# A change to a kernel

A Trainium2 kernel in Tile. Each change is traced through the code before it is run; then its result is given, and at the end why.

## The inputs

From the reference program:

~~~python
D_MODEL = 2048
BATCH = 1
SEQ = 256
DEPTH = 2
EXPAND = 2
D_INNER = EXPAND * D_MODEL
CONV_K = 4
EPS = 1e-6
LRU_WIDTH = D_INNER // 2
LRU_BLOCKS = 16
LRU_BLOCK = LRU_WIDTH // LRU_BLOCKS
LRU_C = 8.0
MLSTM_WIDTH = D_INNER - LRU_WIDTH
MLSTM_HEADS = 4
MLSTM_DV = MLSTM_WIDTH // MLSTM_HEADS
MLSTM_DQK = MLSTM_DV // 2
MLSTM_CHUNK = 64
MLSTM_GATE_IN = MLSTM_HEADS * (2 * MLSTM_DQK + MLSTM_DV)
EVEN_IN = LRU_WIDTH + MLSTM_WIDTH + D_INNER
SSD_HEADDIM = 64
SSD_HEADS = D_INNER // SSD_HEADDIM
SSD_GROUPS = 8
SSD_HPG = SSD_HEADS // SSD_GROUPS
SSD_STATE = 128
SSD_CHUNK = 128
SSD_CONV_DIM = D_INNER + 2 * SSD_GROUPS * SSD_STATE
SSD_IN = D_INNER + SSD_CONV_DIM + SSD_HEADS
N_EVEN = (DEPTH + 1) // 2
N_ODD = DEPTH // 2
HEAD_DIM = 128
ATTN_WIDTH = D_MODEL // 2
N_Q_HEADS = ATTN_WIDTH // HEAD_DIM
N_KV_HEADS = max(1, N_Q_HEADS // 4)
GQA_GROUP = N_Q_HEADS // N_KV_HEADS
KV_WIDTH = N_KV_HEADS * HEAD_DIM
WINDOW = 128
BLOCK = 128
GMLP_HEAD_DIM = 128
CHUNK = 128
def setup_inputs(seed=0):
    out = dict(first_inputs(seed))
    for name, value in second_inputs(seed + 1).items():
        if name != "x":
            out[name + "_2"] = value
    return out
def setup_inputs(seed=0):
    import zlib
    import numpy as np
    out = dict(_drawn_inputs(seed))
    spreads = {}
    factors = {'e_lru_ba': 8.0,
     'e_lru_bx': 8.0,
     'e_conv_m_b': 6.547,
     'e_m_norm': 3.795,
     'norm1_g_2': 3.575,
     'q_norm_g_2': 8.0,
     'k_norm_g_2': 8.0,
     'sink_2': 8.0,
     'sgu_ln_g_2': 8.0,
     'sgu_ln_b_2': 8.0,
     'b_s_2': 7.673,
     'attn_out_g_2': 5.511,
     'sgu_out_g_2': 6.337,
     'norm2_g_2': 5.491,
     'conv_b_2': 8.0}
    for name, (base, spread) in spreads.items():
        noise = np.random.default_rng([zlib.crc32(name.encode()), seed]).standard_normal(out[name].shape)
        drawn = base * np.exp(spread * noise) if base else spread * noise
        out[name] = __import__('jax').numpy.asarray(drawn.astype(out[name].dtype))
    for name, factor in factors.items():
        out[name] = (out[name] * factor).astype(out[name].dtype)
    return out
~~~

## The kernel

This version passes the check below. Parts that the changes do not touch are left out, as marked.

~~~python
from contextlib import ExitStack
import numpy as np
import concourse.bass as bass
import concourse.tile as tile
from concourse import mybir
from concourse._compat import with_exitstack
from concourse.masks import make_identity
F32 = mybir.dt.float32
F32R = mybir.dt.float32r
AF = mybir.ActivationFunctionType
ALU = mybir.AluOpType
AX = mybir.AxisListType
# ... lines 13 to 17 left out
_WIDTHS = [
    ("e_norm", 16), ("cmw", 64), ("cmb", 16), ("wif", 256), ("bif", 8), ("clw", 64), ("clb", 16),
    ("lba", 16), ("lbx", 16), ("lam", 16), ("mnorm", 16), ("o_norm", 16), ("cw", 192), ("cb", 48),
# ... lines 21 to 27 left out
COL = {}
# ... lines 29 to 33 left out
FIRST = COL["wif"][0]
# ... lines 35 to 37 left out
def tile_kernel(ctx: ExitStack, tc: tile.TileContext, d: dict, out, stop_after=None):
    nc = tc.nc
    V, A, G, PE = nc.vector, nc.scalar, nc.gpsimd, nc.tensor
# ... lines 41 to 44 left out
    g2p = ctx.enter_context(tc.tile_pool(name="g2p", bufs=26))
    smp = ctx.enter_context(tc.tile_pool(name="smp", bufs=2))
    psm = ctx.enter_context(tc.tile_pool(name="psm", bufs=2, space=bass.MemoryType.PSUM))
    psa = ctx.enter_context(tc.tile_pool(name="psa", bufs=4, space=bass.MemoryType.PSUM))
# ... lines 49 to 55 stand in the diff
    ones = const.tile([128, 256], F32, name="ones")
    V.memset(ones, 1.0)
    mhalf = const.tile([128, 8], F32, name="mhalf")
    V.memset(mhalf, -0.5)
    def col(name, i, n=1):
        o, w = COL[name]
        return pc[:, o + i : o + i + n]
    def kt(name, dtype=F32R):
        return ktp.tile([128, 4, 2, 256], dtype, tag="kt", name=name)
    def g2(shape, name, dtype=F32):
        return g2p.tile(shape, dtype, tag="g2", name=name)
# ... lines 67 to 69 left out
        return psa.tile(shape, F32, tag="aux", name=name)
    def main_ps():
        return psm.tile([128, 2, 512], F32, tag="mm", name="mm")
    def hi_lo(hi, lo, src):
# ... lines 74 to 88 stand in the diff
        for j in range(0, nk, per):
            h = hlp.tile([128, 1024], F32R, tag="h", name="h")
            l = hlp.tile([128, 1024], F32R, tag="l", name="l")
            hi_lo(h, l, raw[:, j * n : (j + per) * n])
            for i in range(per):
                yield h[:, i * n : i * n + n], l[:, i * n : i * n + n]
    def fm_stream(w, b, c0, nc_):
        for a in range(0, nc_, 2):
# ... lines 97 to 104 left out
            tick()
    def tm_stream(w, b, nu):
        for u in range(nu):
            raw = rawp.tile([128, 2048], F32, tag="raw", name="raw")
            nc.sync.dma_start(out=raw, in_=w[b, u])
            for j, (h, l) in enumerate(split(raw, 4, 512)):
# ... lines 111 to 117 stand in the diff
        for k, h, l in ks:
            x = part(xt, k)
            for f in range(2):
                fs = slice(f * 128, f * 128 + 128)
                PE.matmul(ps[:, f], h[:, fs], x.rearrange("p a t -> p (a t)"), start=(k == 0),
                          stop=False, skip_group_check=True)
                PE.matmul(ps[:, f, 0:256], l[:, fs], x[:, 0], start=False, stop=(k == nk - 1),
                          skip_group_check=True)
        return ps
    def fm_block(w, b, xt, c0=0, nc_=4):
        return fm_mul(fm_stream(w, b, c0, nc_), 4 * nc_, xt)
    def tm_mul(ks, nk, xt):
        ps = main_ps()
        for k, h, l in ks:
            x = part(xt, k)
            for n, (xi, w) in enumerate(((0, h), (0, l), (1, h))):
                for t in range(2):
                    PE.matmul(ps[:, t], x[:, xi, t * 128 : t * 128 + 128], w,
                              start=(k == 0 and n == 0), stop=(k == nk - 1 and n == 2))
        return ps
    def tm_block(w, b, xt, nu=4):
        return tm_mul(tm_stream(w, b, nu), 4 * nu, xt)
    def rsqrt_of(dst, src, scale):
        n = src.shape[-1]
        G.tensor_scalar(dst, src, scale, EPS, ALU.mult, ALU.add)
        G.tensor_tensor(out=dst, in0=dst, in1=mhalf[:, :n], op=ALU.pow)
    def square_sum(src, acc):
        junk = g2(list(src.shape), "junk")
        A.activation(out=junk, in_=src, func=AF.Square, accum_out=acc)
# ... lines 147 to 153 stand in the diff
                V.tensor_scalar(diag[:, t * 128 : t * 128 + 128], ident, self.r[:, t : t + 1], None,
                                ALU.mult)
            yield
            p = aux([128, 256], "rbp")
            PE.matmul(p, ones[:, 0:128], diag, start=True, stop=True)
# ... lines 159 to 175 stand in the diff
            if i:
                G.tensor_tensor(out=acc, in0=acc, in1=sq, op=ALU.add)
        def block(self, i):
            x = xres[:, 2 * i : 2 * i + 2]
            if self.final:
                self.squares(x, self.acc1, i)
                for f in range(2):
                    V.tensor_scalar(x[:, f], x[:, f], col(self.final, 2 * i + f), None, ALU.mult)
            self.squares(x, self.acc, i)
            if i % 2 == 0:
                self.xt[i // 2] = kt(f"xt{i // 2}")
            for f in range(2):
                g = col(self.gain, 2 * i + f)
                hi, lo = (self.xt[i // 2][:, 2 * (i % 2) + f, a] for a in range(2))
# ... lines 190 to 199 stand in the diff
                p = aux([128, 2], "nsp")
                for t in range(2):
                    for f in range(2):
                        PE.matmul(p[:, t : t + 1], acc[:, f, t * 128 : t * 128 + 128], ones[:, 0:1],
# ... lines 204 to 209 left out
            if self.final:
                ss1 = sums(self.acc1, "nsum1")
                rsqrt_of(s1.r, ss1, 1.0 / DM)
                G.tensor_tensor(out=ss, in0=ss, in1=s1.r, op=ALU.mult)
                G.tensor_tensor(out=ss, in0=ss, in1=s1.r, op=ALU.mult)
                rsqrt_of(s.r, ss, 1.0 / DM)
                G.tensor_tensor(out=s.r, in0=s.r, in1=s1.r, op=ALU.mult)
                yield from s.spread()
                yield from s1.spread()
                for i in range(4):
                    yield
                    x = xres[:, 4 * i : 4 * i + 4]
                    V.tensor_tensor(out=x, in0=x, in1=s1.wide(4), op=ALU.mult)
            else:
                rsqrt_of(s.r, ss, 1.0 / DM)
                yield from s.spread()
    def add_block(ps, i):
        x = xres[:, 2 * i : 2 * i + 2]
        for a in range(2):
            V.tensor_tensor(out=x, in0=x, in1=ps[:, :, a * 256 : a * 256 + 256], op=ALU.add)
    def project(w, xt, c0, nc_, after=None):
        for i in range(8):
            add_block(fm_block(w, i, xt, c0, nc_), i)
            if after is not None:
# ... lines 234 to 249 left out
    def evac(dst, ps, s):
        A.activation(out=dst, in_=ps[:, :, 256:512], func=AF.Copy)
        V.tensor_tensor(out=dst, in0=ps[:, :, 0:256], in1=dst, op=ALU.add)
        V.tensor_tensor(out=dst, in0=dst, in1=s.wide(2), op=ALU.mult)
    def causal_in(ps, s, name):
        u = g2([128, 2, 259], name)
        G.memset(u[:, :, 0:3], 0.0)
        evac(u[:, :, 3:259], ps, s)
        return u
    def causal_conv(u, wname, bname, f0, nf, name):
        o = g2([128, 2, 256], name)
        for f in range(2):
            w = lambda tap: col(wname, tap * nf + f0 + f)
            A.activation(out=o[:, f], in_=u[:, f, 3:259], func=AF.Identity,
                         scale=w(3), bias=col(bname, f0 + f))
            for tap in range(3):
                V.scalar_tensor_tensor(
                    out=o[:, f], in0=u[:, f, tap : tap + 256], scalar=w(tap), in1=o[:, f],
                    op0=ALU.mult, op1=ALU.add,
                )
        return o
    def log1p_exp(out, x, np_):
        e = g2([128, 256], "l1pe")[:np_, : x.shape[-1]]
        w = g2([128, 256], "l1pw")[:np_, : x.shape[-1]]
        A.activation(out=e, in_=x, func=AF.Exp)
        V.tensor_scalar(w, e, 1.0, None, ALU.add)
        A.activation(out=out, in_=w, func=AF.Ln)
        V.scalar_tensor_tensor(out=e, in0=w, scalar=-1.0, in1=e, op0=ALU.add, op1=ALU.subtract)
        V.reciprocal(w, w)
        V.tensor_tensor(out=e, in0=e, in1=w, op=ALU.mult)
        V.tensor_tensor(out=out, in0=out, in1=e, op=ALU.subtract)
    def layer_even(xt, s, nxt):
        w_f, w_t, w_out = d["e_in_f"], d["e_in_t"], d["e_w_out"]
        wif = pc[:, COL["wif"][0] : COL["wif"][0] + 256].rearrange("p (c g) -> p c g", g=8)
# ... lines 284 to 290 stand in the diff
            if i == 0:
                xms.append(kt(f"xmhl{j}"))
                xcs.append(kt(f"xmchl{j}"))
            xm, xc = xms[j], xcs[j]
            u = causal_in(ps, s, f"xm{j}")
# ... lines 296 to 299 left out
        def head_qk(j, i):
            dst, scale = ((qs, 1.0), (ks, 1.0 / 16.0))[i]
            ps = fm_block(d["e_qk"], 2 * j + i, [xcs[j]], 0, 1)
            o = g2([128, 2, 256], f"qk{i}{j}")
            A.activation(out=o, in_=ps[:, :, 256:512], func=AF.Copy, scale=scale)
            V.scalar_tensor_tensor(out=o, in0=ps[:, :, 0:256], scalar=scale, in1=o,
# ... lines 306 to 312 stand in the diff
                    "p (h t c) -> p h t c", h=2, t=2))
            pv = tm_block(d["e_vo"], 2 * j, [xms[j]], 1)
            for t in range(2):
                A.activation(out=vs[-1][:, j % 2, t], in_=pv[:, t], func=AF.Copy)
            po = tm_block(d["e_vo"], 2 * j + 1, [xms[j]], 1)
            o = [g2([128, 512], f"og{j}") for _ in range(2)]
            for t in range(2):
                A.activation(out=o[t], in_=po[:, t], func=AF.Sigmoid)
            og.append(o)
        def head_gates(j):
            v = vs[j // 2][:, j % 2]
            vt = [None, None]
            for q in range(2):
                yield
                vt[q] = g2([128, 2, 256], f"vt{j}")
                p = aux([128, 2, 256], "vtp")
                for f in range(2):
                    for t in range(2):
                        PE.transpose(
                            p[:, f, t * 128 : t * 128 + 128],
                            v[:, t, (2 * q + f) * 128 : (2 * q + f + 1) * 128], ident,
                        )
                V.tensor_copy(out=vt[q], in_=p)
            yield
            pg = aux([128, 2, 8], "pg")
            chunks = [(qs[j][:, 0], 2 * j), (qs[j][:, 1], 2 * j + 1), (ks[j][:, 0], 8 + 2 * j),
                      (ks[j][:, 1], 9 + 2 * j)]
            chunks += [(vt[f // 2][:, f % 2], 16 + 4 * j + f) for f in range(4)]
            for t in range(2):
                for n, (a, c_) in enumerate(chunks):
                    PE.matmul(pg[:, t], a[:, t * 128 : t * 128 + 128], wif[:, c_],
                              start=(n == 0 and t == 0), stop=(n == 7), skip_group_check=True)
            V.tensor_tensor(out=gsum, in0=gsum, in1=pg, op=ALU.add)
        hs = sm([128, 2, 4], "mhs", bufs=1)
        def core():
# ... lines 348 to 350 left out
            for i in range(2):
                for t in range(2):
                    PE.transpose(pr[0:4, i, t * 128 : t * 128 + 128], gsum[:, t, 4 * i : 4 * i + 4],
# ... lines 354 to 359 left out
            log1p_exp(gc, tmp, 4)
# ... lines 361 to 363 left out
            V.tensor_tensor_scan(out=gc, data0=on, data1=tmp, initial=0.0, op0=ALU.mult, op1=ALU.add)
            V.tensor_tensor(out=av, in0=ig, in1=gc, op=ALU.subtract)
            V.tensor_tensor_scan(out=mx, data0=on, data1=av, initial=0.0, op0=ALU.mult, op1=ALU.max)
            V.tensor_tensor(out=tmp, in0=gc, in1=mx, op=ALU.add)
# ... lines 368 to 371 left out
            for _ in range(4):
# ... lines 373 to 382 left out
            def weigh(h):
                q, k = qs[h], ks[h]
                pm = aux([128, 256], "pmb")
                PE.matmul(pm, sel[:, h], mx, start=True, stop=True)
                w = g2([128, 384], "mw")
                V.tensor_scalar(w[:, 0:256], pm, cols[:, 0, 0, h : h + 1], 0.0, ALU.subtract, ALU.max)
                V.tensor_scalar(w[:, 256:384], pm[:, 128:256], cols[:, 0, 1, h : h + 1], 0.0,
                                ALU.subtract, ALU.max)
                A.activation(out=w, in_=w, func=AF.Exp, scale=-1.0)
                for c0 in (0, 256):
                    G.affine_select(out=w[:, c0 : c0 + 128], in_=w[:, c0 : c0 + 128],
                                    pattern=[[1, 128]], compare_op=ALU.is_ge, fill=0.0, base=0,
                                    channel_multiplier=-1)
                sc = aux([128, 384], "msc")
                for c in range(2):
                    PE.matmul(sc[:, 0:256], k[:, c, 0:128], q[:, c], start=(c == 0), stop=(c == 1),
                              skip_group_check=True)
                for c in range(2):
                    PE.matmul(sc[:, 256:384], k[:, c, 128:256], q[:, c, 128:256], start=False,
                              stop=(c == 1), skip_group_check=True)
                V.tensor_tensor(out=w, in0=sc, in1=w, op=ALU.mult)
                return w
            def attend(h, w):
                v = vs[h // 2][:, h % 2]
                pd = aux([128, 2], "pd")
                for i, c0 in ((0, 0), (1, 128), (1, 256)):
                    PE.matmul(pd[:, i : i + 1], w[:, c0 : c0 + 128], ones[:, 0:1], start=(c0 == 0),
                              stop=(c0 != 128), skip_group_check=True)
                en = cols[:, 1, :, h]
                V.scalar_tensor_tensor(out=den[:, :, h], in0=pd, scalar=-1.0, in1=en,
                                       op0=ALU.mult, op1=ALU.max)
                V.tensor_tensor(out=den[:, :, h], in0=pd, in1=den[:, :, h], op=ALU.max)
                for t in range(2):
                    pn = aux([128, 512], "pnum")
                    if t == 0:
                        PE.matmul(pn, w[:, 0:128], v[:, 0], start=True, stop=True)
                    else:
                        PE.matmul(pn, w[:, 128:256], v[:, 0], start=True, stop=False)
                        PE.matmul(pn, w[:, 256:384], v[:, 1], start=False, stop=True)
                    square_sum(pn, msq[:, t, h : h + 1])
                    V.tensor_tensor(out=og[h][t], in0=pn, in1=og[h][t], op=ALU.mult)
            w = weigh(0)
            for h in range(4):
                yield
                nxt_w = weigh(h + 1) if h < 3 else None
                attend(h, w)
# ... lines 429 to 431 left out
            G.tensor_tensor(out=hs, in0=den, in1=den, op=ALU.mult)
            G.tensor_tensor(out=hs, in0=hs, in1=msq, op=ALU.mult)
            hf, df = (x.rearrange("p t h -> p (t h)") for x in (hs, den))
            rsqrt_of(hf, hf, 1.0 / 512.0)
            G.tensor_tensor(out=hf, in0=hf, in1=df, op=ALU.mult)
        c8 = sm([128, 16], "c8", bufs=1)
        t8 = sm([128, 16], "t8", bufs=1)
        lam = col("lam", 0, 16)
        V.scalar_tensor_tensor(out=t8, in0=lam, scalar=-1.0, in1=lam, op0=ALU.mult, op1=ALU.min)
        log1p_exp(c8, t8, 128)
        V.tensor_scalar(t8, lam, -1.0, 0.0, ALU.mult, ALU.max)
        V.tensor_tensor(out=c8, in0=c8, in1=t8, op=ALU.add)
        V.tensor_scalar(c8, c8, 8.0, None, ALU.mult)
        yl = [None] * 4
        def lru_x(b):
            wg = g2([128, 2, 2, 128], "wg")
            nc.sync.dma_start(out=wg, in_=d["lru_w"][b])
# ... lines 449 to 455 stand in the diff
                gx = g2([128, 2, 256], "gx")
                for i, (g_, bn) in enumerate(((ga, "lba"), (gx, "lbx"))):
                    p = aux([128, 2, 256], "pgate")
                    for f in range(2):
                        PE.matmul(p[:, f], wg[:, i, f], xc[:, f], start=True, stop=True)
                    for f in range(2):
                        A.activation(out=g_[:, f], in_=p[:, f], func=AF.Sigmoid,
                                     bias=col(bn, 2 * b + f))
                for f in range(2):
                    V.tensor_scalar(ga[:, f], ga[:, f], c8[:, 2 * b + f : 2 * b + f + 1], None, ALU.mult)
# ... lines 466 to 471 left out
                V.scalar_tensor_tensor(out=th, in0=sq, scalar=1.0, in1=th, op0=ALU.add, op1=ALU.mult)
                A.activation(out=th, in_=th, func=AF.Sqrt)
                V.tensor_tensor(out=gx, in0=gx, in1=th, op=ALU.mult)
# ... lines 475 to 488 stand in the diff
            y = yl[b // 2][:, 2 * (b % 2) : 2 * (b % 2) + 2]
            hi_lo(y[:, :, 0], y[:, :, 1], zz)
        for i, ps in enumerate([head_in(0, i) for i in range(2)]):
            head_x(0, i, ps)
        for j in range(4):
            head_vo(j)
            for i in range(2 if j < 3 else 0):
                head_x(j + 1, i, head_in(j + 1, i))
                head_qk(j, i)
        prev = lru_x(0)
        head_qk(3, 0)
# ... lines 500 to 518 stand in the diff
                z = g2([128, 512], "zm")
                A.activation(out=z, in_=pz[:, t], func=AF.Silu, scale=s.of(t))
# ... lines 521 to 527 stand in the diff
        w_f, w_t, w_out = d["o_in_f"], d["o_in_t"], d["o_w_out"]
        bcs = []
        def state_in(b, ps=None):
            u = causal_in(ps or fm_block(w_f, 16 + b, xt), s, f"bc{b}")
            o = causal_conv(u, "cw", "cb", 32 + 2 * b, 48, f"bcc{b}")
            A.activation(out=o, in_=o, func=AF.Silu)
            bcs.append(o)
        first = [fm_block(w_f, 16 + b, xt) for b in range(2)]
        for b in range(2):
            state_in(b, first[b])
# ... lines 538 to 540 left out
        for j in range(2):
# ... lines 542 to 545 left out
            for k in range(8):
                kk = 8 * j + k
                x = part(xt, kk)
                hk, lk = (w[:, k].rearrange("p a b -> p (a b)") for w in (h, l))
                PE.matmul(pdt, hk, x.rearrange("p a t -> p (a t)"), start=(kk == 0), stop=False,
                          skip_group_check=True)
                PE.matmul(pdt[:, 0:256], lk, x[:, 0], start=False, stop=(kk == 15),
                          skip_group_check=True)
        dtt, csb = g2([128, 2, 256], "dtt"), g2([128, 256], "csb")
# ... lines 555 to 561 stand in the diff
        log1p_exp(cs, tmp, 128)
        V.scalar_tensor_tensor(out=dt, in0=dt, scalar=0.0, in1=cs, op0=ALU.max, op1=ALU.add)
        ea = sm([128, 1], "ea", bufs=1)
        A.activation(out=ea, in_=col("alog", 0), func=AF.Exp)
        V.tensor_scalar(tmp, dt, ea, -1.0, ALU.mult, ALU.mult)
        for c in range(2):
            sl = slice(c * 128, c * 128 + 128)
            V.tensor_tensor_scan(out=cs[:, sl], data0=ones[:, sl], data1=tmp[:, sl], initial=0.0,
                                 op0=ALU.mult, op1=ALU.add)
        csx = sm([128, 256], "csx", dtype=F32R, bufs=1)
        A.activation(out=csx, in_=cs, func=AF.Copy)
        V.tensor_tensor(out=csx[64:128], in0=cs[64:128], in1=csx[64:128].bitcast(F32), op=ALU.subtract)
        idd = sm([128, 64], "idd", dtype=F32R, bufs=1)
        V.tensor_tensor(out=idd, in0=ident[:, 0:64], in1=ident[:, 64:128], op=ALU.add)
# ... lines 576 to 580 left out
        def columns():
            for _ in range(5):
                yield
            pt = aux([128, 6, 64], "pdtt")
# ... lines 585 to 591 stand in the diff
            res = []
            for i in range(2):
                u = causal_in(fm_block(w_f, 2 * g + i, xt), s, f"xs{g}")
                xs = causal_conv(u, "cw", "cb", 4 * g + 2 * i, 48, f"xsc{g}")
                A.activation(out=xs, in_=xs, func=AF.Silu)
                res.append(xs)
# ... lines 598 to 609 stand in the diff
                    PE.transpose(p[:, f * 128 : f * 128 + 128],
                                 xs[f // 2][:, f % 2, t * 128 : t * 128 + 128], ident)
                V.tensor_tensor(out=e8(xdt[t]), in0=e8(p), in1=bc(dtT[:, t, hs_], 64), op=ALU.mult)
                V.tensor_tensor(out=e8(yy[t]), in0=e8(p), in1=bc(col("dskip", 8 * g, 8), 64),
# ... lines 614 to 624 left out
            for i in range(4):
                if i % 2 == 0:
                    yield
                dq = g2([128, 2, 2, 128], f"dd{g}_{i}")
# ... lines 629 to 647 left out
                dd.append(dq)
            yield
            for t in range(2):
# ... lines 651 to 654 left out
                              skip_group_check=True)
                V.tensor_tensor(out=yy[t], in0=yy[t], in1=p, op=ALU.add)
            p = aux([128, 512], "pyo")
# ... lines 658 to 696 stand in the diff
        project(w_out, ys[2], 6, 2, nxt.block)
    def rope_tables_for(g_row, cs_t, name):
        gb = sm([128, 128], "gb", bufs=1)
# ... lines 700 to 708 left out
    def head_norm_rope(src, nh, tables, t, r, r2, scale):
        cg, sg = tables
        n = nh * 128
        raw = g2([128, 512], "hraw")[:, :n]
        A.activation(out=raw, in_=src, func=AF.Copy)
        sq = g2([128, 512], "hsq")[:, :n]
        G.tensor_tensor(out=sq, in0=raw, in1=raw, op=ALU.mult)
        ms = sm([128, 4], "hms")[:, :nh]
        h3 = lambda a: a.rearrange("p (h c) -> p h c", h=nh)
        V.tensor_reduce(out=ms, in_=h3(sq), axis=AX.X, op=ALU.add)
        G.tensor_scalar(ms, ms, r2[:, t : t + 1], EPS, ALU.mult, ALU.add)
        G.tensor_tensor(out=ms, in0=ms, in1=mhalf[:, :nh], op=ALU.pow)
        G.tensor_scalar(ms, ms, r[:, t : t + 1], scale, ALU.mult, ALU.mult)
        V.tensor_tensor(out=h3(raw), in0=h3(raw), in1=bc(ms, 128), op=ALU.mult)
        for a, b in ((0, 64), (64, 0)):
            G.tensor_tensor(out=h3(sq)[:, :, a : a + 64], in0=h3(raw)[:, :, b : b + 64],
                            in1=sg[:, t, a : a + 64].unsqueeze(1).to_broadcast([128, nh, 64]),
                            op=ALU.mult)
        V.tensor_tensor(out=h3(raw), in0=h3(raw),
                        in1=cg[:, t].unsqueeze(1).to_broadcast([128, nh, 128]), op=ALU.mult)
        V.tensor_tensor(out=raw, in0=raw, in1=sq, op=ALU.add)
        return raw
# ... lines 731 to 735 left out
    def layer_mix(l, xt, s, nxt):
        w_in, w_o = d[f"w_in_{l}"], d[f"w_o_{l}"]
        L = f"_{l}"
# ... lines 739 to 741 left out
        tq = rope_tables_for(d["q_norm_g"][l], cs_t, "rq")
        lngb = [[g2([128, 512], f"ln{n}{i}") for i in range(2)] for n in "gb"]
        for n, tiles in zip("gb", lngb):
            for i in range(2):
                nc.sync.dma_start(
                    out=tiles[i],
                    in_=d[f"sgu_ln_{n}"][l, i * 512 : i * 512 + 512].partition_broadcast(128))
        wsT = [g2([128, 4, 128], f"wsT{q}") for q in range(2)]
        def spatial_weights():
            for q in range(2):
                wraw = g2([128, 4, 128], "wsraw")
                nc.sync.dma_start(out=wraw, in_=d["w_s"][l, :, 4 * q : 4 * q + 4])
                yield
                p = aux([128, 4, 128], "wsp")
# ... lines 756 to 762 stand in the diff
        at = at.rearrange("p a b c -> p (a b c)").rearrange("p (h t c) -> p h t c", h=2, t=2)
        ssa = sm([128, 2, 2], "ssa")
        def turn_k(raws):
            yield
            yield
# ... lines 768 to 775 stand in the diff
                for i in range(4):
                    PE.transpose(p[:, i], raws[t][:, i * 128 : i * 128 + 128], ident)
                for i in range(2):
# ... lines 779 to 786 stand in the diff
                sc = []
                for i in range(2):
                    z = g2([128, 2, 256], "s")
                    p = aux([128, 2, 256], "sp")
                    for e in range(2):
                        PE.matmul(p[:, e], qT[i][:, e, t * 128 : t * 128 + 128], kT[:, hk],
# ... lines 793 to 803 left out
                    sc.append(z)
# ... lines 805 to 808 left out
                for e in range(4):
                    z = sc[e // 2][:, e % 2]
                    A.activation(out=z, in_=z, func=AF.Exp, bias=m[:, e : e + 1],
# ... lines 812 to 819 stand in the diff
                    for e in range(4):
# ... lines 821 to 827 stand in the diff
                        PE.matmul(po[:, e], pT[kc][:, e], vv[:, kc, hk * 128 : hk * 128 + 128],
                                  start=(e == 0 and kc == 0), stop=(kc == 1), skip_group_check=True)
# ... lines 830 to 840 stand in the diff
            for hk in range(2):
# ... lines 842 to 860 stand in the diff
        raws = []
# ... lines 862 to 872 stand in the diff
            ps = tm_block(w_in, 5 + i, xt)
            for t in range(2):
                A.activation(out=vn[:, t, i * 512 : i * 512 + 512], in_=ps[:, t],
# ... lines 876 to 878 left out
        V.tensor_reduce(out=mu, in_=sv, axis=AX.X, op=ALU.add)
# ... lines 880 to 886 left out
        V.tensor_reduce(out=rv, in_=sv2, axis=AX.X, op=ALU.add)
        rsqrt_of(rv, rv, 1.0 / 1024.0)
        for t in range(2):
            for i in range(2):
                f = vn[:, t, i * 512 : i * 512 + 512]
# ... lines 892 to 898 stand in the diff
            for t in range(2):
                yield
                for q in range(2):
                    p = aux([128, 4, 128], "fp")
                    for h in range(4):
                        hh = 4 * q + h
                        PE.matmul(p[:, h], wsT[q][:, h], vn[:, t, hh * 128 : hh * 128 + 128],
                                  start=(h == 0), stop=True, skip_group_check=True)
# ... lines 907 to 914 stand in the diff
            zs = []
            for t in range(2):
# ... lines 917 to 923 stand in the diff
                square_sum(f, ssg[:, t, i : i + 1])
        rs = sm([128, 2], "rs")
        V.tensor_reduce(out=rs, in_=ssg, axis=AX.X, op=ALU.add)
        rsqrt_of(rs, rs, 1.0 / 1024.0)
        def sgu_out(i):
            for t in range(2):
# ... lines 930 to 942 stand in the diff
        w_up, w_down = d[f"w_up_{l}"], d[f"w_down_{l}"]
        L = f"_{l}"
        hts = []
        def half(b, ps):
            u = g2([128, 2, 258], "fu")
            G.memset(u[:, :, 0::257], 0.0)
            evac(u[:, :, 1:257], ps, s)
            o = g2([128, 2, 256], "fo")
            for f in range(2):
                w = lambda tap: col("fw" + L, tap * 88 + 2 * b + f)
                A.activation(out=o[:, f], in_=u[:, f, 1:257], func=AF.Identity,
                             scale=w(1), bias=col("fb" + L, 2 * b + f))
                for tap in (0, 2):
                    V.scalar_tensor_tensor(
                        out=o[:, f], in0=u[:, f, tap : tap + 256], scalar=w(tap), in1=o[:, f],
                        op0=ALU.mult, op1=ALU.add,
                    )
            return o
        def pair(b):
# ... lines 962 to 970 left out
            hts.append(h)
# ... lines 972 to 983 left out
    def store(i):
        nc.sync.dma_start(out=out[:, 2 * i : 2 * i + 2], in_=xres[:, 2 * i : 2 * i + 2])
    def done(stage):
        if stop_after != stage:
            return False
        drain()
        for i in range(8):
# ... lines 991 to 1019 stand in the diff
    k, n = w.shape
    return np.ascontiguousarray(
        w.reshape(k // 512, 4, 128, n // 256, 256).transpose(3, 0, 2, 1, 4)
# ... lines 1023 to 1028 left out
def pack(a):
# ... lines 1030 to 1036 left out
    for name, key in (
        ("e_norm", "e_norm"), ("clb", "e_conv_l_b"), ("lba", "e_lru_ba"), ("lbx", "e_lru_bx"),
        ("lam", "e_lru_lam"), ("cmb", "e_conv_m_b"), ("o_norm", "o_norm"), ("cb", "o_conv_b"),
# ... lines 1040 to 1049 left out
    put("bif", np.broadcast_to(a["e_b_if"], (128, 8)))
# ... lines 1051 to 1068 left out
def host_arrays(inputs):
    a = {k: np.asarray(v) for k, v in inputs.items()}
    res = {
        "pc": pack(a),
# ... lines 1073 to 1110 left out
def kernel(**inputs):
    from concourse.bass_utils import run_bass_kernel_spmd
# ... lines 1113 to 1116 left out
~~~

## The check

Each version is built for the chip and then run in the instruction-level simulator with its race detector on. The run must end, and the outputs must be finite and agree with the reference within bounds. A version can fail by a data race, a semaphore race, a deadlock, NaN or inf, wrong values, a read of memory that it has not written, or a refusal by the build. The simulator fills memory that was never written with NaN and refuses most reads of bytes that still belong to an earlier tile. Tile gives a tile its slot at its first write; tiles of one tag take their slots in the order in which the code first writes them, while other ready work may be reordered; a deadlock over slots is found when the kernel is built. The race detector takes semaphore waits and drains, with what follows from them, as order. Queue order serves between TensorE's matmuls and transposes, except in the row-tile case below; on another engine it does not order a compute instruction's write after an earlier compute instruction's read, whatever the distance. It also counts as data races, when nothing orders them, two engines on one PSUM bank and 32-partition quadrant, reads included; two matmuls from different row tiles of one tiling mode into one bank and quadrant; and two Pool instructions in which different Q7 cores both read or both write the same 16 partitions, the cores being counted from each operand's start partition. A wait on an engine's compute instruction covers its earlier compute instructions. Most reads of SBUF or PSUM bytes last written under another tensor's name are refused, padding included.

## Change 1, to the kernel above

~~~diff
--- before.py
+++ after.py
@@ -49,7 +49,7 @@
     pc = const.tile([128, NCOL], F32, name="pc")
     nc.sync.dma_start(out=pc[:, :FIRST], in_=d["pc"][:, :FIRST])
     xres = const.tile([128, 16, S], F32, name="xres")
-    for i in range(4):
+    def load_x(i):
         nc.sync.dma_start(out=xres[:, 4 * i : 4 * i + 4], in_=d["xT"][:, 4 * i : 4 * i + 4])
     ident = const.tile([128, 128], F32, name="ident")
     make_identity(nc, ident)
@@ -74,15 +74,30 @@
         A.activation(out=hi, in_=src, func=AF.Copy)
         V.tensor_tensor(out=lo, in0=src, in1=hi.bitcast(F32), op=ALU.subtract)
     tasks = []
+    class Task:
+        def __init__(self, steps):
+            self.steps, self.over = steps, False
+            tasks.append(self)
+        def step(self):
+            if not self.over and next(self.steps, tasks) is tasks:
+                self.over = True
+                tasks.remove(self)
+        def finish(self):
+            while not self.over:
+                self.step()
+    class Parts:
+        def __init__(self, n):
+            self.tiles, self.tasks = [None] * n, [None] * n
+        def make(self, i, steps):
+            self.tasks[i] = Task(self.run(i, steps))
+        def run(self, i, steps):
+            yield from steps
+            assert self.tiles[i] is not None
     def tick():
         for g in list(tasks):
-            if next(g, tasks) is tasks:
-                tasks.remove(g)
+            g.step()
     def drain():
         while tasks:
-            tick()
-    def ensure(ready):
-        while not ready():
             tick()
     def split(raw, nk, n):
         per = 1024 // n
@@ -111,7 +126,14 @@
                 yield 4 * u + j, h, l
             tick()
     def part(xt, k):
-        ensure(lambda: xt[k // 4] is not None)
+        if isinstance(xt, Norm):
+            while xt.n <= k:
+                xt.task.step()
+            xt = xt.xt
+        elif isinstance(xt, Parts):
+            if xt.tiles[k // 4] is None:
+                xt.tasks[k // 4].finish()
+            xt = xt.tiles
         return xt[k // 4][:, k % 4]
     def fm_mul(ks, nk, xt):
         ps = main_ps()
@@ -147,7 +169,10 @@
     class Scale:
         def __init__(self, name):
             self.r, self.rb = sm([128, 2], name + "r"), sm([128, 256], name + "rb")
-            self.ready = False
+            self.ready, self.task = False, None
+        def ensure(self):
+            while not self.ready:
+                self.task.step()
         def spread(self):
             diag = g2([128, 256], "diag")
             for t in range(2):
@@ -159,17 +184,17 @@
             V.tensor_copy(out=self.rb, in_=p)
             self.ready = True
         def wide(self, n):
-            ensure(lambda: self.ready)
+            self.ensure()
             return self.rb.unsqueeze(1).to_broadcast([128, n, 256])
         def of(self, t):
-            ensure(lambda: self.ready)
+            self.ensure()
             return self.r[:, t : t + 1]
     class Norm:
         def __init__(self, gain, final=None):
             self.gain, self.final = gain, final
             self.acc = g2([128, 2, 256], "nacc")
             self.acc1 = g2([128, 2, 256], "nacc1") if final else None
-            self.xt = [None] * 4
+            self.xt, self.n, self.task = [None] * 4, 0, None
         def squares(self, x, acc, i):
             sq = g2([128, 2, 256], "nsq") if i else acc
             A.activation(out=sq, in_=x, func=AF.Square)
@@ -190,10 +215,16 @@
                 A.activation(out=hi, in_=x[:, f], func=AF.Copy, scale=g)
                 V.scalar_tensor_tensor(out=lo, in0=x[:, f], scalar=g, in1=hi.bitcast(F32),
                                        op0=ALU.mult, op1=ALU.subtract)
-        def finish(self):
+            self.n = 2 * i + 2
+        def finish(self, before=()):
             s = Scale("n")
             s1 = Scale("f") if self.final else None
-            tasks.append(self.steps(s, s1))
+            def run():
+                yield from before
+                yield from self.steps(s, s1)
+            self.task = s.task = Task(run())
+            if s1:
+                s1.task = s.task
             return s
         def steps(self, s, s1):
             def sums(acc, name):
@@ -284,7 +315,7 @@
         gsum = sm([128, 2, 8], "gsum", bufs=1)
         for t in range(2):
             V.tensor_copy(out=gsum[:, t], in_=col("bif", 0, 8))
-        qs, ks, og, vs, xms, xcs = [], [], [], [], [], []
+        qs, ks, og, vs, xms, xcs, gates = [], [], [], [], [], [], []
         def head_in(j, i):
             return fm_block(w_f, 8 + 2 * j + i, xt)
         def head_x(j, i, ps):
@@ -306,7 +337,7 @@
                                    op0=ALU.mult, op1=ALU.add)
             dst.append(o)
             if i:
-                tasks.append(head_gates(j))
+                gates.append(Task(head_gates(j)))
         def head_vo(j):
             if j % 2 == 0:
                 vs.append(kt(f"v{j}", F32).rearrange("p a b c -> p (a b c)").rearrange(
@@ -449,7 +480,6 @@
             u = causal_in(fm_block(w_f, b, xt), s, f"xl{b}")
             xc = causal_conv(u, "clw", "clb", 2 * b, 16, f"xlc{b}")
             hh = g2([128, 2, 256], f"lh{b}")
-            over = []
             def steps():
                 yield
                 ga = g2([128, 2, 256], "ga")
@@ -475,14 +505,12 @@
                 for f in range(2):
                     V.tensor_tensor_scan(out=hh[:, f], data0=ga[:, f], data1=gx[:, f],
                                          initial=0.0, op0=ALU.mult, op1=ALU.add)
-                over.append(True)
-            tasks.append(steps())
-            return hh, over
-        def lru_z(b, hh, over):
+            return hh, Task(steps())
+        def lru_z(b, hh, task):
             zz = g2([128, 2, 256], f"zl{b}")
             evac(zz, fm_block(w_f, 16 + b, xt), s)
             A.activation(out=zz, in_=zz, func=AF.Silu)
-            ensure(lambda: over)
+            task.finish()
             V.tensor_tensor(out=zz, in0=zz, in1=hh, op=ALU.mult)
             if b % 2 == 0:
                 yl[b // 2] = kt(f"yl{b}")
@@ -500,19 +528,20 @@
         head_qk(3, 1)
         for b in range(8):
             if b == 1:
-                drain()
-                tasks.append(core())
+                for g in gates:
+                    g.finish()
+                core_task = Task(core())
             cur = lru_x(b + 1) if b < 7 else None
             lru_z(b, *prev)
             prev = cur
-        drain()
-        ym = [None] * 4
+        core_task.finish()
+        ym = Parts(4)
         def mix_m(j):
             yield
             y = kt(f"ym{j}")
             yield from to_feature(y, lambda t, f: og[j][t][:, f * 128 : f * 128 + 128],
                                   lambda f: col("mnorm", 4 * j + f))
-            ym[j] = y
+            ym.tiles[j] = y
         for j in range(4):
             pz = tm_block(w_t, j, xt)
             for t in range(2):
@@ -521,7 +550,7 @@
                 V.scalar_tensor_tensor(out=og[j][t], in0=og[j][t], scalar=hs[:, t, j : j + 1],
                                        in1=z, op0=ALU.mult, op1=ALU.mult)
         for i in range(4):
-            tasks.append(mix_m(i))
+            ym.make(i, mix_m(i))
         project(w_out, yl, 0, 4)
         project(w_out, ym, 4, 4, nxt.block)
     def layer_odd(xt, s, nxt):
@@ -555,7 +584,7 @@
         dt, tmp, cs = dtt[:, 0], dtt[:, 1], csb
         A.activation(out=dt, in_=pdt[:, 256:512], func=AF.Copy)
         V.tensor_tensor(out=dt, in0=pdt[:, 0:256], in1=dt, op=ALU.add)
-        ensure(lambda: s.ready)
+        s.ensure()
         V.tensor_tensor(out=dt, in0=dt, in1=s.rb, op=ALU.mult)
         V.tensor_scalar(dt, dt, col("dtb", 0), None, ALU.add)
         V.scalar_tensor_tensor(out=tmp, in0=dt, scalar=-1.0, in1=dt, op0=ALU.mult, op1=ALU.min)
@@ -585,7 +614,7 @@
             for i, (a, c) in enumerate(((dt, 0), (dt, 1), (cs, 0), (cs, 1), (tmp, 0), (tmp, 1))):
                 PE.transpose(pt[:, i], a[0:64, c * 128 : c * 128 + 128], ident[0:64, 0:64])
             V.tensor_copy(out=tt, in_=pt)
-        tasks.append(columns())
+        columns_task = Task(columns())
         for b in range(2, 8):
             state_in(b)
         def group_x(g):
@@ -598,12 +627,12 @@
             xss.append(res)
         def e8(a):
             return a.rearrange("p (e c) -> p e c", e=8)
-        def scan_steps(g, done):
+        def scan_steps(g, yy):
             hs_ = slice(8 * g, 8 * g + 8)
             xs = xss[g]
             yield
             xdt = [g2([128, 512], f"xdt{g}") for _ in range(2)]
-            yy = [g2([128, 512], f"yy{g}") for _ in range(2)]
+            yy += [g2([128, 512], f"yy{g}") for _ in range(2)]
             for t in range(2):
                 p = aux([128, 512], "xstp")
                 for f in range(4):
@@ -658,39 +687,39 @@
             PE.matmul(p, cb[:, 1], xdec, start=True, stop=True)
             V.tensor_tensor(out=e8(xdec), in0=e8(p), in1=bc(ecT[:, hs_], 64), op=ALU.mult)
             V.tensor_tensor(out=yy[1], in0=yy[1], in1=xdec, op=ALU.add)
-            done.append(yy)
-        def group_z(g, done):
+        def group_z(g, yy, task):
             pz = tm_block(w_t, g, xt)
             z = [g2([128, 512], f"z{g}") for _ in range(2)]
             ss = sm([128, 2], "gss")
             rg = sm([128, 2], "grg")
             for t in range(2):
                 A.activation(out=z[t], in_=pz[:, t], func=AF.Silu, scale=s.of(t))
-            ensure(lambda: done)
-            yy = done[0]
+            task.finish()
             for t in range(2):
                 V.tensor_tensor(out=yy[t], in0=yy[t], in1=z[t], op=ALU.mult)
                 square_sum(yy[t], ss[:, t : t + 1])
                 rsqrt_of(rg[:, t : t + 1], ss[:, t : t + 1], 1.0 / 512.0)
                 A.activation(out=yy[t], in_=yy[t], func=AF.Copy, scale=rg[:, t : t + 1])
-            tasks.append(turn_y(g, yy))
+            place, at = where[g]
+            ys[place].make(at, turn_y(g, yy))
         def turn_y(g, yy):
             yield
             y = kt(f"y{g}")
             yield from to_feature(y, lambda t, f: yy[t][:, f * 128 : f * 128 + 128],
                                   lambda f: col("gnorm", 4 * g + f))
             place, at = where[g]
-            ys[place][at] = y
+            ys[place].tiles[at] = y
         xss = []
-        ys = [[None] * 4, [None] * 2, [None] * 2]
+        ys = [Parts(4), Parts(2), Parts(2)]
         where = [(0, i) for i in range(4)] + [(1, 0), (1, 1), (2, 0), (2, 1)]
         group_x(0)
+        columns_task.finish()
         for g in range(8):
-            done = []
-            tasks.append(scan_steps(g, done))
+            yy = []
+            task = Task(scan_steps(g, yy))
             if g < 7:
                 group_x(g + 1)
-            group_z(g, done)
+            group_z(g, yy, task)
             if g == 4:
                 project(w_out, ys[0], 0, 4)
         project(w_out, ys[1], 4, 2)
@@ -756,7 +785,7 @@
                 for h in range(4):
                     PE.transpose(p[:, h], wraw[:, h], ident)
                 A.activation(out=wsT[q], in_=p, func=AF.Copy)
-        mix = [[None] * 2, [None] * 2]
+        mix = [Parts(2), Parts(2)]
         kT = g2([128, 2, 256], "kT")
         vv = g2([128, 2, 256], "vv")
         at = kt("at", F32)
@@ -768,8 +797,8 @@
             for t in range(2):
                 turn_heads(kT[:, :, t * 128 : t * 128 + 128], raws[t], 2)
         def attend(hk, raws):
-            for _ in range(3):
-                yield
+            yield
+            yield
             qT = [g2([128, 2, 256], f"qT{hk}") for _ in range(2)]
             for t in range(2):
                 p = aux([128, 4, 128], "hp")
@@ -779,8 +808,7 @@
                     A.activation(out=qT[i][:, :, t * 128 : t * 128 + 128], in_=p[:, 2 * i : 2 * i + 2],
                                  func=AF.Copy)
             sk = col("sink" + L, 4 * hk, 4)
-            for t in range(2):
-                yield
+            def weigh(t):
                 m = sm([128, 4], "am")
                 dn = sm([128, 4], "adn")
                 ek = sm([128, 4], "aek")
@@ -812,8 +840,8 @@
                                  accum_out=dn[:, e : e + 1])
                 V.tensor_tensor(out=dn, in0=dn, in1=ek, op=ALU.add)
                 V.reciprocal(dn, dn)
-                yield
-                yield
+                return sc, dn
+            def turned(sc):
                 pT = []
                 for kc in range(2):
                     p = aux([128, 4, 128], "ptp")
@@ -821,7 +849,8 @@
                         PE.transpose(p[:, e], sc[e // 2][:, e % 2, kc * 128 : kc * 128 + 128], ident)
                     pT.append(g2([128, 4, 128], "pT"))
                     V.tensor_copy(out=pT[kc], in_=p)
-                yield
+                return pT
+            def values(t, pT, dn):
                 po = aux([128, 4, 128], "po")
                 for e in range(4):
                     for kc in range(2):
@@ -830,11 +859,18 @@
                 V.tensor_tensor(out=at[:, hk, t].rearrange("p (h c) -> p h c", h=4), in0=po,
                                 in1=bc(dn, 128), op=ALU.mult)
                 square_sum(at[:, hk, t], ssa[:, t, hk : hk + 1])
-        def attention():
-            for hk in range(2):
-                while qraws[hk] is None:
+            for t in range(2):
+                yield
+                sc, dn = weigh(t)
+                yield
+                yield
+                pT = turned(sc)
+                yield
+                values(t, pT, dn)
+        def attention_out(tasks2):
+            for task in tasks2:
+                while not task.over:
                     yield
-                yield from attend(hk, qraws[hk])
             ra = sm([128, 2], "ra")
             V.tensor_reduce(out=ra, in_=ssa, axis=AX.X, op=ALU.add)
             rsqrt_of(ra, ra, 1.0 / 1024.0)
@@ -842,19 +878,17 @@
                 for t in range(2):
                     A.activation(out=at[:, hk, t], in_=at[:, hk, t], func=AF.Copy,
                                  scale=ra[:, t : t + 1])
-            yield
             for hk in range(2):
+                yield
                 m = kt(f"mix{hk}")
                 yield from to_feature(m, lambda t, f: at[:, hk, t, f * 128 : f * 128 + 128],
                                       lambda f: col("aog" + L, 4 * hk + f))
-                mix[0][hk] = m
-                yield
-        qraws = [None, None]
-        tasks.append(spatial_weights())
+                mix[0].tiles[hk] = m
+        Task(spatial_weights())
         ps = tm_block(w_in, 2, xt)
         ps_q = tm_block(w_in, 0, xt)
         r = s.r
-        ensure(lambda: s.ready)
+        s.ensure()
         r2 = sm([128, 2], "r2")
         G.tensor_tensor(out=r2, in0=r, in1=r, op=ALU.mult)
         G.tensor_scalar(r2, r2, 1.0 / 128.0, None, ALU.mult)
@@ -862,11 +896,13 @@
         for t in range(2):
             A.activation(out=vv[:, t], in_=ps[:, t, 256:512], func=AF.Copy, scale=r[:, t : t + 1])
             raws.append(head_norm_rope(ps[:, t, 0:256], 2, tk, t, r, r2, 1.0))
-        tasks.append(turn_k(raws))
-        tasks.append(attention())
+        Task(turn_k(raws))
+        heads = []
         for hk in range(2):
             ps = tm_block(w_in, 1, xt) if hk else ps_q
-            qraws[hk] = [head_norm_rope(ps[:, t], 4, tq, t, r, r2, 128.0 ** -0.5) for t in range(2)]
+            heads.append(Task(attend(hk, [head_norm_rope(ps[:, t], 4, tq, t, r, r2, 128.0 ** -0.5)
+                                          for t in range(2)])))
+        out_task = Task(attention_out(heads))
         vn = kt("vn", F32).rearrange("p a b c -> p (a b c)").rearrange("p (t c) -> p t c", t=2)
         sv = sm([128, 2, 2], "sv")
         for i in range(2):
@@ -892,7 +928,6 @@
                 V.scalar_tensor_tensor(out=f, in0=f, scalar=rv[:, t : t + 1], in1=lngb[0][i],
                                        op0=ALU.mult, op1=ALU.mult)
                 V.tensor_tensor(out=f, in0=f, in1=lngb[1][i], op=ALU.add)
-        gated = []
         def gate():
             yield
             yield
@@ -907,8 +942,7 @@
                     V.tensor_tensor(
                         out=vn[:, t, q * 512 : q * 512 + 512].rearrange("p (h c) -> p h c", h=4),
                         in0=p, in1=bc(col("bs" + L, 4 * q, 4), 128), op=ALU.add)
-            gated.append(True)
-        tasks.append(gate())
+        gate_task = Task(gate())
         ssg = sm([128, 2, 2], "ssg")
         for i in range(2):
             ps = tm_block(w_in, 3 + i, xt)
@@ -917,7 +951,7 @@
                 z = g2([128, 512], "gu")
                 A.activation(out=z, in_=ps[:, t], func=AF.Gelu_apprx_tanh, scale=r[:, t : t + 1])
                 zs.append(z)
-            ensure(lambda: gated)
+            gate_task.finish()
             for t in range(2):
                 f = vn[:, t, i * 512 : i * 512 + 512]
                 V.tensor_tensor(out=f, in0=f, in1=zs[t], op=ALU.mult)
@@ -930,13 +964,14 @@
                 f = vn[:, t, i * 512 : i * 512 + 512]
                 A.activation(out=f, in_=f, func=AF.Copy, scale=rs[:, t : t + 1])
             yield
-            yield
             m = kt(f"mix{2 + i}")
             yield from to_feature(m, lambda t, f: vn[:, t, (4 * i + f) * 128 : (4 * i + f + 1) * 128],
                                   lambda f: col("sog" + L, 4 * i + f))
-            mix[1][i] = m
+            mix[1].tiles[i] = m
         for i in range(2):
-            tasks.append(sgu_out(i))
+            mix[1].make(i, sgu_out(i))
+        for task in heads + [out_task]:
+            task.finish()
         project(w_o, mix[0], 0, 2)
         project(w_o, mix[1], 2, 2, nxt.block)
     def layer_ffn(l, xt, s, after):
@@ -991,29 +1026,33 @@
             store(i)
         return True
     n0 = Norm("e_norm")
-    for i in range(8):
-        n0.block(i)
-        if i == 3:
-            nc.sync.dma_start(out=pc[:, FIRST:], in_=d["pc"][:, FIRST:])
-    s = n0.finish()
+    def first():
+        for i in range(8):
+            if i % 2 == 0:
+                load_x(i // 2)
+            n0.block(i)
+            yield
+        nc.sync.dma_start(out=pc[:, FIRST:], in_=d["pc"][:, FIRST:])
+        yield
+    s = n0.finish(first())
     n1 = Norm("o_norm")
-    layer_even(n0.xt, s, n1)
+    layer_even(n0, s, n1)
     if done(0):
         return
     s = n1.finish()
     cur = Norm("n1_0", "fg")
-    layer_odd(n1.xt, s, cur)
+    layer_odd(n1, s, cur)
     if done(1):
         return
     for l in range(2):
         s = cur.finish()
         na = Norm(f"n2_{l}")
-        layer_mix(l, cur.xt, s, na)
+        layer_mix(l, cur, s, na)
         if done(2 + 2 * l):
             return
         s = na.finish()
         cur = Norm("n1_1") if l == 0 else None
-        layer_ffn(l, na.xt, s, cur.block if cur else store)
+        layer_ffn(l, na, s, cur.block if cur else store)
         if l == 0 and done(3):
             return
 def fm(w):
~~~

### Trace

1. Hunks in order.
- Lines 49-55: the loop issuing four `xres` loads becomes `def load_x(i)`, called later.
- Lines 74-103: `Task`, `Parts`, `tick` through `g.step()`; `ensure` is gone.
- `part`: takes a `Norm`, a `Parts` or a list.
- `Scale`, `Norm`: `ensure`, `n`, `task`; `finish(before)` wraps a generator and emits nothing at the call.
- Layer even: `gates`, `lru_x`/`lru_z` with a task handle, two `drain()` calls replaced, `ym` as `Parts`.
- Layer odd: `s.ensure()`, `columns_task`, `yy` filled by the task, `ys` as three `Parts`.
- Layer mix: `attend` is one task per `hk`, `attention_out`, fewer yields, `gate_task`, final `finish` loop.
- Main: `first()` holds `load_x`, `n0.block` and the DMA of `pc[:, FIRST:]`; layers receive the `Norm`.

2. `Task.step`: `next(self.steps, tasks) is tasks` is true only when the generator ends, since its yields give None. `over` is then set and the entry removed. `tick` iterates `list(tasks)`, and a task already over is skipped. Could a generator be re-entered? `Norm.steps` calls `s1.wide(4)`, which calls `ensure`, but `yield from s1.spread()` has already set `ready`, so no step is taken. `attention_out` only reads `task.over`. No re-entry is printed.

3. `part` on `n0`: for k=0, `n` is 0, so one step runs `load_x(0)` and `n0.block(0)`, giving n=2. k=1 passes on n=2. For k=2 another step or tick runs block 1 and n=4. The last, k=15, needs block 7, which gives n=16. The loop ends. `xt.xt[k // 4]` is made at even i, before `n` rises. Each `load_x(i // 2)` fills four feature rows before blocks i and i+1 read them: load 0 fills 0..3, and blocks 0 and 1 read 0..1 and 2..3. The last, load 3, fills 12..15 for blocks 6 and 7. Closed by `if i % 2 == 0: load_x(i // 2)` standing in front of `n0.block(i)`.

4. The columns of `pc`. At the start only `pc[:, :FIRST]` is loaded, with `FIRST = COL["wif"][0]`. By `_WIDTHS` the order is e_norm 16, cmw 64, cmb 16, then wif 256, bif 8, clw, clb, lba, lbx, lam. The lines that fill `COL` are left out; with running offsets FIRST is 96 and bif starts at 352. `n0.block` needs e_norm, which lies in 0..15. Good for that reader.

5. Who writes `pc[:, FIRST:]`, and when? Before the change the DMA was emitted at i == 3 of a plain loop, ahead of `layer_even`. Now it is the line after the eighth block inside `first()`, and `first()` is a generator. `n0.finish(first())` builds `run()` and `Task(run())`; the constructor only stores the generator and appends. `n1 = Norm("o_norm")` calls `g2` and runs no task. So on entry to `layer_even(n0, s, n1)` no step has run.

6. Which reads of `pc` come before the first step? The entry of `layer_even` forms `wif`, an access pattern only. Then `gsum = sm(...)` and `V.tensor_copy(out=gsum[:, t], in_=col("bif", 0, 8))` for t=0,1. `col` returns `pc[:, o : o + n]`, here columns 352..359, beyond FIRST. Is any tick or step printed between `Task(run())` and this copy? The diff context shows the copy right below `gsum`, with only names bound above it. None. The copy is traced while those bytes have no earlier writer.

7. Could Tile still put the DMA first? It tracks dependences by traced accesses: the copy is a read, the later DMA a write of the same bytes, so the edge is write after read and the DMA waits for the copy. Reordering cannot turn it round. The copy reads never-written SBUF, which the simulator fills with NaN. `pc` has a slot from its first DMA, but that DMA covered only 0..FIRST-1.

8. A second such reader: `lam = col("lam", 0, 16)` feeds `V.scalar_tensor_tensor(out=t8, in0=lam, ...)`, traced in `layer_even` ahead of `head_in(0, i)`, the first stream that can step the task. It also precedes the DMA. `c8` then enters `ga` of every lru block, and `gsum` enters all gates. Either path leads towards the output.

9. Later readers of the tail: `clw` in `lru_x(0)` comes after the head blocks, whose k runs to 15 and whose ticks go further, so the DMA is out by then. cmw and cmb for `head_x` lie below FIRST. `wif` in `head_gates` is read after several streams. Only bif and lam are exposed.

10. Task order in layer even: `gates` collects four tasks and all finish before `core()` is made, so `gsum` is summed first. `core_task.finish()` stands before `hs` is used. Closed by `for g in gates: g.finish()`.

11. Layer odd: `columns_task.finish()` runs before any `scan_steps`, so `dtT` and its relatives are written. `yy` is an empty list extended inside the task; `group_z` indexes it only after `task.finish()`. `ys[place].make(at, ...)` starts before `project` asks, and `part` finishes it when the tile is None.

12. Layer mix: `attend` reads `kT` only after three yields, and `turn_k`, earlier in the list, works after two; each tick steps it first. `mix[0]` has no tasks of its own, but `out_task.finish()` fills both tiles before `project`. `gate_task.finish()` precedes the use of `vn`. The scaling of `xres` by `s1.wide(4)` goes with ticks of the many streams ahead of `project`.

13. Slots: the g2 ring has 26 and the kt count is not printed, so a total cannot be formed. The moved tasks still emit each allocation together with its work, and no cycle shows in the printed lines.

14. Weighing: the unwritten read in steps 6 and 8 is met on every schedule, among the first Vector instructions. A slot cycle is only possible. The cause is the read of `pc[:, FIRST:]` ahead of its only load. The forecast is a failure by a read of never-written memory.

Verdict before the run: it reads memory that it has not written, or goes out of bounds (chance of passing: 4 in 100).

### Result

The version read memory that it had not written, or went out of bounds.

~~~text
RuntimeError: Attempt to read data for sbuf tensor pc_79 (id: 6) accessed memory that's uninitialized
~~~

## Trying a fix

Steps 5 to 8 found it: pc_79 in the message is the tile pc, and the uninitialized bytes lie in pc[:, FIRST:], read for bif and lam before first() takes any step. That load must be issued ahead of layer_even, so it moves out of the generator.

~~~diff
--- before.py
+++ after.py
@@ -1033,6 +1033,5 @@
             n0.block(i)
             yield
-        nc.sync.dma_start(out=pc[:, FIRST:], in_=d["pc"][:, FIRST:])
-        yield
+    nc.sync.dma_start(out=pc[:, FIRST:], in_=d["pc"][:, FIRST:])
     s = n0.finish(first())
     n1 = Norm("o_norm")
~~~

The tail load is now traced before every read of bif and lam, so those reads wait for it, while load_x and the blocks stay lazy. No tile is added; the task merely loses one yield after block 7. The remaining risk is a fault that the early stop hid: an ordering slip in layer_odd or layer_mix. Chance of passing: 86 in 100.

The patched version passed the check.

The run confirms that the order of the load was the fault and that nothing behind it fails the check; the patched version was not run on a chip. The patch cures it: `bif` and `lam` now wait for a load traced ahead of them. It gives up one part of the change, the tail's load inside `first()`, and issues it before every `load_x`. Stepping the task past the load at the entry of `layer_even` would order it too, but would trace all eight blocks ahead of the layer.

## Why change 1 failed

A read traced before its only writer finds unwritten bytes, and Tile orders the later write behind that read. The message shows the unwritten read of `pc`; the order of the two comes from the code. Before the change, the plain loop issued the load at `i == 3`, ahead of `layer_even`, which protected both reads.

A chip would be harmed: the gate bias and `c8` would come from whatever bytes SBUF held. This was not run on a chip.

The trace in hindsight. The forecast was right. Step 6 decided it, with step 5 showing that no step of `first()` had run and step 7 that the DMA cannot pass the earlier read. Step 8's second reader holds too. The offsets in step 4 recount to 96 and 352, but rest on the left-out lines that fill `COL`. Step 13 formed no slot total, and step 12's remark on the `xres` scaling going "with ticks of the many streams" counts no ticks. The failing result does not settle the task order; the patched version keeps that task scheme and passed, which removes the task-order doubt for the simulator only.

To carry over. When a load moves from straight-line code into a generator stepped on demand, list every read of those bytes and find, for each, the call that has forced the generator past the load before that read is traced.
